# A change to a kernel

A Trainium2 kernel in Tile for eight cores. Each change is traced through the code before it is run; then its result is given, and at the end why.

## The inputs

From the reference program:

~~~python
D_MODEL = 1024
BATCH = 1
SEQ = 512
DEPTH = 2
GRID_W = 64
CTX_LEN = 256
N_MIXERS = 2
N_HEADS = 16
HEAD_DIM = D_MODEL // N_HEADS
NA_KH = 8
NA_KW = 16
SWA_KV_HEADS = 4
SWA_GROUP = N_HEADS // SWA_KV_HEADS
SWA_WINDOW = 128
SWA_BLOCK = 128
D_FF = 4 * D_MODEL
ROPE_BASE = 10000.0
NORM_EPS = 1e-6
NEG_INF = -1e30
N_NA_LAYERS = (DEPTH + 1) // 2
N_SWA_LAYERS = DEPTH // 2
kernel_name = "hybrid_natten_swa_prefix_dit"
_drawn_inputs = setup_float32
def setup_float32(seed: int = 0) -> dict:
    key = jax.random.key(0)
    ks = jax.random.split(key, 24)
    f = jnp.float32
    d = D_MODEL
    kv_w = SWA_KV_HEADS * HEAD_DIM
    def nrm(k, shape, scale):
        return jax.random.normal(k, shape, f) * scale
    return {
        "x": nrm(ks[0], (BATCH, SEQ, d), 1.0),
        "c": nrm(ks[1], (BATCH, d), 1.0),
        "ctx": nrm(ks[2], (BATCH, CTX_LEN, d), 1.0),
        "c_ctx": nrm(ks[3], (d,), 1.0),
        "ada_w": nrm(ks[4], (DEPTH, d, 6 * d), 0.5 * d ** -0.5),
        "ada_b": nrm(ks[5], (DEPTH, 6 * d), 0.02),
        "g_mix": 1.0 + nrm(ks[6], (DEPTH, d), 0.02),
        "g_mlp": 1.0 + nrm(ks[7], (DEPTH, d), 0.02),
        "mlp_w1": nrm(ks[8], (DEPTH, d, D_FF), d ** -0.5),
        "mlp_w2": nrm(ks[9], (DEPTH, D_FF, d), D_FF ** -0.5),
        "na_wqkv": nrm(ks[10], (N_NA_LAYERS, d, 3 * d), d ** -0.5),
        "na_q_gain": 1.0 + nrm(ks[11], (N_NA_LAYERS, HEAD_DIM), 0.02),
        "na_k_gain": 1.0 + nrm(ks[12], (N_NA_LAYERS, HEAD_DIM), 0.02),
        "na_rpb": nrm(ks[13], (N_NA_LAYERS, N_HEADS, 2 * NA_KH - 1, 2 * NA_KW - 1), 0.1),
        "na_wo": nrm(ks[14], (N_NA_LAYERS, d, d), d ** -0.5),
        "swa_wqkv": nrm(ks[15], (N_SWA_LAYERS, d, d + 2 * kv_w), d ** -0.5),
        "swa_q_gain": 1.0 + nrm(ks[16], (N_SWA_LAYERS, HEAD_DIM), 0.02),
        "swa_k_gain": 1.0 + nrm(ks[17], (N_SWA_LAYERS, HEAD_DIM), 0.02),
        "swa_sink": nrm(ks[18], (N_SWA_LAYERS, N_HEADS), 0.5),
        "swa_wo": nrm(ks[19], (N_SWA_LAYERS, d, d), d ** -0.5),
    }
def setup_float32(seed=0):
    import zlib
    import numpy as np
    out = dict(_drawn_inputs(seed))
    spreads = {}
    factors = {'g_mix': 8.0,
     'g_mlp': 4.422,
     'na_q_gain': 8.0,
     'na_k_gain': 8.0,
     'na_rpb': 8.0,
     'swa_q_gain': 8.0,
     'swa_k_gain': 8.0,
     'swa_sink': 8.0}
    for name, (base, spread) in spreads.items():
        noise = np.random.default_rng([zlib.crc32(name.encode()), seed]).standard_normal(out[name].shape)
        drawn = base * np.exp(spread * noise) if base else spread * noise
        out[name] = __import__('jax').numpy.asarray(drawn.astype(out[name].dtype))
    for name, factor in factors.items():
        out[name] = (out[name] * factor).astype(out[name].dtype)
    return out
def setup_inputs():
    return {k: jnp.asarray(v).astype(jnp.bfloat16) for k, v in setup_float32(0).items()}
~~~

## The kernel

This version passes the check below. Parts that the changes do not touch are left out, as marked.

~~~python
import numpy as np
import ml_dtypes
from concourse import mybir
import concourse.bass as bass
BF = mybir.dt.bfloat16
F32 = mybir.dt.float32
FR = mybir.dt.float32r
I32 = mybir.dt.int32
AF = mybir.ActivationFunctionType
ALU = mybir.AluOpType
AX = mybir.AxisListType
G8 = [list(range(8))]
ALL = ("core_a", "core_b", "hbm")
EPS = 1e-6
NEG = -1e30
MAGIC = 1597463007
def input_shard_spec():
    return {
        "c": (None, ALL),
        "c_ctx": (ALL,),
        "ada_w": (None, ALL, None),
        "na_rpb": (None, ALL, None, None),
        "na_wo": (None, None, ALL),
        "swa_wo": (None, None, ALL),
        "swa_sink": (None, ALL),
        "mlp_w1": (None, None, ALL),
        "mlp_w2": (None, ALL, None),
    }
def _consts():
    ident = np.eye(128, dtype=np.float32)
    rev = ident[::-1].copy()
    kc = np.arange(32)[None, :, None]
    p = np.arange(128)[::-1]
    ci = (p // 8)[:, None, None]
    m = np.zeros((128, 3, 32, 8), np.float32)
    for t, (c0, k0) in enumerate(((0, 0), (16, 8), (48, 32))):
# ... lines 37 to 40 left out
        m[:, t] = np.broadcast_to(np.where(ok, 0.0, NEG), (128, 32, 8))
    q = np.arange(128)[:, None]
    k = np.arange(128)[None, :]
    lo = np.where(k >= q, 0.0, NEG)
    up = np.where(k <= q, 0.0, NEG)
# ... lines 46 to 49 left out
    inv = 10000.0 ** (-np.arange(16, dtype=np.float32) / 16)
    ang = np.stack([row[:, None] * inv, col[:, None] * inv], 1).astype(np.float32)
    cos, sin = np.cos(ang), np.sin(ang)
    c2 = np.stack([cos, cos], 2).reshape(4, 128, 64)
# ... lines 54 to 56 left out
def kernel(tc, ins, outs):
    nc = tc.nc
    V, S, P, T = nc.vector, nc.scalar, nc.gpsimd, nc.tensor
    out = outs[0]
    pid = nc.sync.partition_id()
    big_np, rope_np = _consts()
    big_d = nc.inline_tensor(big_np, name="kbig")
    rope_d = nc.inline_tensor(rope_np, name="krope")
    from contextlib import ExitStack
    with ExitStack() as es:
        ET = mybir.EngineType
# ... lines 68 to 73 left out
        def sb(shape, dt, name=None):
            cnt[0] += 1
            return pool.tile(shape, dt, name=name or f"t{cnt[0]}")
        def wk(shape, dt, tag, bufs=2):
            cnt[0] += 1
            return work.tile(shape, dt, name=f"w{cnt[0]}", tag=tag, bufs=bufs)
        def tg(shape, dt, tag):
            cnt[0] += 1
            return pool.tile(shape, dt, name=f"g{cnt[0]}", tag=tag)
        def ps(shape, dt=F32):
            cnt[0] += 1
            return psp.tile(shape, dt, name=f"p{cnt[0]}", tag="ps")
        def psS(dt=F32):
            cnt[0] += 1
            return pss.tile([128, 1024], dt, name=f"s{cnt[0]}", tag="S")
        narrow = [False]
        held = [None]
        def aux():
            return ps([128, 512]) if narrow[0] else psS()
        def after(inst, dep):
            tc.add_manual_dep(inst.ins, dep.ins.name, mybir.DependencyInfo(
                mybir.DependencyClass.Sync, mybir.DependencyReason.DATA), reason="load order")
        def bcast(dst, src, pat, stream, kind="repeat"):
            with tc.collective(replica_groups=G8, shared_outs=[dst], sems=1, stream=stream) as cc:
                (recv,) = cc.sems
                inc = cc.remote_dma_broadcast_einops(dst, src, remote_sem=recv, **{kind: pat})
                return cc.wait_inc(recv, inc, acquire=[dst])
        AGP = "R p f -> S p R f"
        A2AP = "R p S f -> S p R f"
# ... lines 103 to 112 left out
        xt = {c: tg([128, 2, 1024], BF, "re" + c) for c in "CAB"}
        nc.sync.dma_start(out=vc[0:1, :], in_=ins["c"][:, :])
        nc.scalar.dma_start(out=vc[1:2, :], in_=ins["c_ctx"][:].rearrange("(a f) -> a f", a=1))
        nc.sync.dma_start(out=adaw0[:, 0:2048], in_=ins["ada_w"][0, :, 0:2048])
        nc.scalar.dma_start(out=big[:, 0:256], in_=big_d[:, 0:256])
        nc.scalar.dma_start(out=vecA[0:16, :], in_=ada_b[0, 0:2048].rearrange("(a f) -> a f", f=128))
# ... lines 119 to 122 left out
        for row, nm in ((16, "na_q_gain"), (17, "na_k_gain")):
            for hh in range(2):
                P.dma_start(out=vec[row:row + 1, hh * 64:hh * 64 + 64], in_=ins[nm][:, :])
        nc.sync.dma_start(out=xt["C"][:], in_=ins["ctx"][0].rearrange("(j p) f -> p j f", p=128))
        def wq_load(m):
            return nc.sync.dma_start(out=wq0[:, :, m * 128:m * 128 + 128],
                                     in_=ins["na_wqkv"][0].rearrange("(k p) f -> p k f", p=128)[:, :, bass.ds(pid * 128 + m * 1024, 128)])
        wq_load(0)
# ... lines 131 to 153 left out
        p0g = bcast(part0G[:], part0[:].rearrange("p i v -> p (i v)"), AGP, "m")
        after(wq_load(2), p0)
        for i, c in enumerate("AB"):
            xv = ins["x"][0].rearrange("(r c) f -> c r f", c=64)
            for j in range(2):
                c0 = i * 32 + j * 16
                nc.sync.dma_start(out=xt[c][:, j, :], in_=xv[c0:c0 + 16])
        X = sb([128, 2, 272], BF, "X")
        P.memset(X[:], 0.0)
        for c in range(16):
            src = bass.AP(ins["na_rpb"], 0, [[31, 8], [465, 2], [1, 248]])
            nc.sync.dma_start(out=X[c * 8:c * 8 + 8, :, 16 - c:264 - c], in_=src)
        nc.sync.dma_start(out=big[:, 256:], in_=big_d[:, 256:])
        sinkr = sb([1, 2], BF, "sinkr")
        nc.sync.dma_start(out=sinkr[:], in_=ins["swa_sink"][:, :])
        gb = sb([128, 2, 64], BF, "gb")
        nc.sync.dma_start(out=gb[:, 0, :], in_=ins["swa_q_gain"][0, :].partition_broadcast(128))
        nc.sync.dma_start(out=gb[:, 1, :], in_=ins["swa_k_gain"][0, :].partition_broadcast(128))
        rope = sb([128, 2, 4, 64], F32, "rope")
        nc.sync.dma_start(out=rope[:].rearrange("p a b c -> p (a b c)"), in_=rope_d[:, :])
        chain = [p0g, p0g]
        def chained(inst, depth=2):
            after(inst, chain[-depth])
            chain.append(inst)
        chained(nc.sync.dma_start(out=adaw0[:, 2048:4096], in_=ins["ada_w"][0, :, 2048:4096]))
        chained(nc.sync.dma_start(out=adaw0[:, 4096:6144], in_=ins["ada_w"][0, :, 4096:6144]))
        wo, w1, w2 = {}, {}, {}
        def load_layer(i):
            depth = 2 - i
            wo[i] = sb([128, 8, 128], BF)
            w1[i] = sb([128, 8, 512], BF) if i == 0 else tg([128, 8, 512], BF, "whi0")
            w2[i] = sb([128, 4, 1024], BF) if i == 0 else tg([128, 4, 1024], BF, "whi1")
            chained(nc.sync.dma_start(out=wo[i][:], in_=ins["na_wo" if i == 0 else "swa_wo"][0].rearrange("(k p) f -> p k f", p=128)), depth)
            w1v = ins["mlp_w1"][i].rearrange("(k p) f -> p k f", p=128)
            w2v = ins["mlp_w2"][i].rearrange("(k p) f -> p k f", p=128)
            for q in range(2):
                chained(nc.sync.dma_start(out=w1[i][:, q * 4:q * 4 + 4, :], in_=w1v[:, q * 4:q * 4 + 4, :]), depth)
            for q in range(2):
                chained(nc.sync.dma_start(out=w2[i][:, q * 2:q * 2 + 2, :], in_=w2v[:, q * 2:q * 2 + 2, :]), depth)
        load_layer(0)
        uG = {"C": tg([128, 8, 256], BF, "ugC"), "L": tg([128, 8, 512], BF, "ugL")}
        ms0 = {"C": sb([128, 2], F32), "L": sb([128, 4], F32)}
        def x_in(c, key, t0, g, ev):
            pt = psS(BF)
            for e in range(2):
                for j in range(2):
                    T.transpose(pt[:, e * 256 + j * 128:e * 256 + j * 128 + 128], xt[c][:, j, (g * 2 + e) * 128:(g * 2 + e) * 128 + 128], idb)
            dst = uG[key][:, g * 2:g * 2 + 2, t0 * 128:t0 * 128 + 256]
            src = pt[:, 0:512].rearrange("p (e t) -> p e t", e=2)
            if ev is V:
                V.tensor_copy(dst, src)
            else:
                S.copy(dst, src)
        def x_sq(c, key, t0):
            for j in range(2):
                sq = wk([128, 1024], BF, "sq", 1)
                S.activation(sq[:], xt[c][:, j, :], AF.Square, accum_out=ms0[key][:, t0 + j:t0 + j + 1])
        SQ = {}
        def ssq_send(c):
            pq = aux()[:, 0:2]
            for j in range(2):
                T.matmul(pq[:, j:j + 1], SQ[c][:, j * 128:j * 128 + 128], onesc[:], start=True, stop=True)
            def post():
                own_ = sb([128, 2], F32)
                V.tensor_copy(own_[:], pq)
                allq = sb([128, 8, 2], F32)
                bcast(allq[:], own_[:], AGP, "q" + c)
                QQ[c] = allq
            return post
# ... lines 223 to 235 left out
        def stats_b(st, keep=0):
            nt = st["nt"]
            pr = aux()
            for j in range(nt):
                T.matmul(pr[0:2, j * 128:j * 128 + 128], st["st2"][:, j, :], idb, start=True, stop=True)
            for _ in range(keep):
                T.matmul(pr[:, 512:768], idb, big[:, 0:256], start=True, stop=True)
            rows = sb([2, nt * 128], BF)
            st["rows"] = rows
            return lambda: S.copy(rows[:], pr[0:2, 0:nt * 128])
        def st_a(c):
            ms = sb([128, 2], F32)
            V.tensor_reduce(ms[:], QQ[c][:].rearrange("p r j -> p j r"), AX.X, ALU.add)
            ST[c] = stats_a(ms, 2, VV[c])
        def st_b(c, keep=0):
            return stats_b(ST[c], keep)
        QQ, ST = {}, {}
        VV = {"C": 1, "A": 0, "B": 0}
# ... lines 254 to 268 left out
        def brow_a(shG, w, width):
            nb = width // 128
            pb = aux()
            for m in range(nb):
                for k in range(8):
                    T.matmul(pb[:, m * 2:m * 2 + 2], w[:, k, m * 128:m * 128 + 128], shG[:, k, :], start=(k == 0), stop=(k == 7))
            col = sb([128, 2 * nb], BF)
            return (col, nb), lambda: V.tensor_copy(col[:], pb[:, 0:2 * nb])
        def brow_b(cn):
            col, nb = cn
            pb = aux()
            for m in range(nb):
                T.matmul(pb[0:2, m * 128:m * 128 + 128], col[:, m * 2:m * 2 + 2], idb, start=True, stop=True)
            r = sb([2, nb * 128], BF)
            return r, lambda: S.copy(r[:], pb[0:2, 0:nb * 128])
        def do(f):
            p = f()
            if p:
                p()
        whi, wlo = {}, {}
        def fold(v):
            whi[v] = tg([128, 8, 384], BF, f"whi{v}")
            wlo[v] = tg([128, 8, 256], BF, f"wlo{v}")
            for k in range(8):
                if v == 1 and k % 2 == 0:
                    S.activation(whi[v][:, k, :], wq0[:, k, :], AF.Copy, scale=a0[:, k, v:v + 1])
                else:
                    V.tensor_scalar(whi[v][:, k, :], wq0[:, k, :], a0[:, k, v:v + 1], None, ALU.mult)
        def fold_lo(v):
            for k in range(8):
                V.scalar_tensor_tensor(wlo[v][:, k, :], wq0[:, k, 0:256], a0[:, k, v:v + 1], whi[v][:, k, 0:256], ALU.mult, ALU.subtract)
# ... lines 300 to 316 left out
        def own_mods2(layer, rec, js):
            vT = vBT[:]
            nm = len(js)
            md = sb([128, nm, 2], F32)
            V.tensor_reduce(md[:].rearrange("p m v -> p (m v)"), rec[:].rearrange("p r f -> p f r"), AX.X, ALU.add)
            V.tensor_tensor(md[:], md[:], vT[:, layer * 6 + js[0]:layer * 6 + js[-1] + 1].unsqueeze(2).to_broadcast([128, nm, 2]), ALU.add)
            for mi, j in enumerate(js):
                own[layer, j] = md[:, mi, :]
        def amul(layer, j, grow):
            a = sb([128, 2], F32)
            V.tensor_scalar(a[:], own[layer, j], 1.0, vBT[:, grow - 24:grow - 23], ALU.add, ALU.mult)
            return a
        def gather_sh(lst, stream):
            n = len(lst)
            s_ = sb([128, n, 2], F32)
            for i, (l, j) in enumerate(lst):
                V.tensor_copy(s_[:, i, :], own[l, j])
            g = sb([128, 8, n * 2], F32)
            bcast(g[:], s_[:].rearrange("p n v -> p (n v)"), AGP, stream)
            return g
        def gather_sh2(g, n):
            res = []
            for i in range(n):
                b = sb([128, 8, 2], BF)
                V.tensor_copy(b[:], g[:, :, i * 2:i * 2 + 2])
                res.append(b)
            return res
        gqk = sb([128, 1], F32, "gqk")
        vBT = sb([128, 18], F32, "vBT")
        def vec_t():
            vps = psS(BF)
            T.transpose(vps[:, 0:18], vec[:], idb[0:18, 0:18])
            V.tensor_copy(vBT[:], vps[:, 0:18])
            V.scalar_tensor_tensor(gqk[:], vBT[:, 16:17], 0.125, vBT[:, 17:18], ALU.mult, ALU.mult)
        def warm(n):
            w = held[0] or aux()
            for _ in range(n):
                T.matmul(w[:, 0:256], idb, big[:, 0:256], start=True, stop=True)
        QB = {}
# ... lines 356 to 360 left out
        def qkv0_hi(c, v, tiles, zs, ks):
            for k in ks:
                for z, j in zip(zs, tiles):
                    T.matmul(z[:], uG[c][:, k, j * 128:j * 128 + 128], whi[v][:, k, :], start=(k == 0), stop=False)
        def qkv0_lo(c, v, tiles, zs, ks):
            for k in ks:
                for z, j in zip(zs, tiles):
                    T.matmul(z[:, 0:256], uG[c][:, k, j * 128:j * 128 + 128], wlo[v][:, k, :], start=False, stop=False)
        def qkv0_b(c, zs, tiles):
            st = sx[c]
            for i, j in enumerate(tiles):
                T.matmul(zs[i][:], st["rows"][:, j * 128:j * 128 + 128], b0[:], start=False, stop=True)
        def qkv0_fin(c, zs, tiles, late=False):
# ... lines 374 to 385 left out
            def post():
                qns = []
                for i, j in enumerate(tiles):
                    qn = wk([128, 256], FR, "qn", 4)
                    qns.append(qn)
                    V.tensor_tensor(qn[:].rearrange("p (h d) -> p h d", h=4), zs[i][:, 0:256].rearrange("p (h d) -> p h d", h=4),
                                    rq[:, i * 4:i * 4 + 4].unsqueeze(2).to_broadcast([128, 4, 64]), ALU.mult)
                for i, j in enumerate(tiles):
                    S.activation(Vt[c, j][:], zs[i][:, 256:384], AF.Copy, scale=st["rstd"][:, j:j + 1])
                QB["q"] = qns
                return qns
            return post if late else post()
        def qkv0_tr(c, qns, tiles):
            pt = aux()
            for i, qn in enumerate(qns):
                T.matmul(pt[:, i * 128:i * 128 + 128], qn[:, 0:128], idr[:], start=True, stop=True)
                T.matmul(pt[:, 256 + i * 128:384 + i * 128], qn[:, 128:256], idr[:], start=True, stop=True)
            tok = slice(tiles[0] * 128, tiles[0] * 128 + 256)
            def post():
                S.activation(qT[c][:, tok], pt[:, 0:256], AF.Copy, scale=gqk[:])
                V.tensor_copy(kT[c][:, tok], pt[:, 256:512])
            return post
        ucnt = [0]
        class Unit:
            def __init__(self, smm, n, vts, po, hh, post, o=0):
                self.o = o
                self.smm, self.n, self.vts, self.po, self.hh, self.post = smm, n, vts, po, hh, post
                self.i = ucnt[0]
                ucnt[0] += 1
            def s(self):
                self.sp = psS()
                self.smm(self.sp)
            def mx(self):
                self.nm = wk([128, 1], F32, "nm", 4)
                V.reduce_max(self.nm[:], self.sp[:, self.o:self.o + self.n], AX.X, negate=True)
                self.pr = wk([128, 641], BF, "pr", 3)
                self.l = wk([128, 1], F32, "l", 4)
                S.activation(self.pr[:, 0:self.n], self.sp[:, self.o:self.o + self.n], AF.Exp, bias=self.nm[:], accum_out=self.l[:])
            def norm(self):
                w = len(self.vts) * 128
                V.reciprocal(self.l[:], self.l[:])
                self.pn = wk([128, 640], BF, "pn", 3)
                V.tensor_scalar(self.pn[:, 0:w], self.pr[:, 0:w], self.l[:], None, ALU.mult)
            def tr(self):
                w = len(self.vts) * 128
                tp = ps([128, w], BF)
                for t in range(len(self.vts)):
                    T.transpose(tp[:, t * 128:t * 128 + 128], self.pn[:, t * 128:t * 128 + 128], idb)
                self.PT = wk([128, 640], BF, "PT", 4)
                if self.i % 4:
                    S.copy(self.PT[:, 0:w], tp[:])
                else:
                    V.tensor_copy(self.PT[:, 0:w], tp[:])
            def pv(self):
                hh = self.hh
                if hh == 0:
                    self.po.append(ps([128, 128]))
                po = self.po[0]
                for t, vt in enumerate(self.vts):
                    T.matmul(po[hh * 64:hh * 64 + 64, :], vt, self.PT[:, t * 128:t * 128 + 128], start=(t == 0), stop=(t == len(self.vts) - 1))
        def run_units(us, fills, lag, hold):
# ... lines 447 to 471 left out
            narrow[0] = False
            held[0] = None
        oT = {c: sb([128, 256], BF, "oT" + c) for c in "CAB"}
        oG = {}
        def ag_o(c):
            oG[c] = tg([128, 8, 256], BF, "re" + c)
            bcast(oG[c][:], oT[c][:], AGP, c)
        def ev_o(c, b, last):
            def f(po):
                V.tensor_copy(oT[c][:, b * 128:b * 128 + 128], po[:])
                if last:
                    ag_o(c)
            return f
        def units_ctx():
            us = []
            for b in range(2):
                po = []
                for hh in range(2):
                    hs = slice(hh * 64, hh * 64 + 64)
                    def smm(sp, hs=hs, b=b):
                        T.matmul(sp[:, 0:256], qT["C"][hs, b * 128:b * 128 + 128], kT["C"][hs, :], start=True, stop=True)
                    us.append(Unit(smm, 256, [Vt["C", j][:, hs] for j in range(2)], po, hh, ev_o("C", b, b == 1) if hh else None))
            return us
        def units_lat():
            us = []
            for b in range(4):
# ... lines 498 to 500 left out
                for hh in range(2):
                    hs = slice(hh * 64, hh * 64 + 64)
                    def smm(sp, hs=hs, b=b, hh=hh, w0=w0):
                        q = qT["L"][hs, b * 128:b * 128 + 128]
                        T.matmul(sp[:, 0:256], rev, Bt[:, hh, (0, 1, 1, 2)[b], :], start=True, stop=False)
                        T.matmul(sp[:, 0:256], q, kT["L"][hs, w0:w0 + 256], start=False, stop=True)
                        T.matmul(sp[:, 256:512], q, kT["C"][hs, :], start=True, stop=True)
                    us.append(Unit(smm, 512, [t[:, hs] for t in (*vl, Vt["C", 0], Vt["C", 1])], po, hh,
                                   ev_o("AB"[b // 2], b % 2, b % 2 == 1) if hh else None))
            return us
        warm(10)
# ... lines 512 to 518 left out
        do(lambda: stats_b(sx["C"]))
        c0, cp = brow_a(sh0, wq0, 384)
        cp()
        fold_lo(0)
        zA = [ps([128, 384]) for _ in range(2)]
        for g in range(4):
            qkv0_hi("L", 0, (0, 1), zA, (2 * g, 2 * g + 1))
            if g == 0:
                b0, cp = brow_b(c0)
                cp()
            if g == 1:
                qkv0_b("C", zC, (0, 1))
# ... lines 531 to 541 left out
        HB = lambda ks: qkv0_hi("L", 0, (2, 3), zB, ks)
        LB = lambda ks: (lambda: qkv0_lo("L", 0, (2, 3), zB, ks))
# ... lines 544 to 551 left out
        def fin_b():
            qkv0_b("L", zB, (2, 3))
            return qkv0_fin("L", zB, (2, 3), True)
        def tr_b():
            do(lambda: qkv0_tr("L", QB["q"], (2, 3)))
            for i, s_ in enumerate((64, 192, 320)):
                a, b = s_ // 128, s_ // 128 + 1
                P.tensor_copy(Vs[i][0:64, :], Vt["L", a][64:128, :])
                P.tensor_copy(Vs[i][64:128, :], Vt["L", b][0:64, :])
        def mods_0():
            QB["rec"] = own_mods(0, adaw0, [2, 3, 4, 5], "m")
        Bt = sb([128, 2, 3, 256], BF, "Bt")
        for hh in range(2):
            for t, base in ((0, 16), (1, 8), (2, 0)):
                xv = bass.AP(X[:].tensor, X[:, hh, base:base + 1].offset, [list(X[:].ap[0]), [1, 32], [31, 8]])
                P.tensor_tensor(Bt[:, hh, t, :].rearrange("p (k r) -> p k r", r=8), xv,
                                big[:, 512 + t * 256:768 + t * 256].rearrange("p (k r) -> p k r", r=8), ALU.add)
        a_mlp0, g0, sh_m0 = [None], [None], [None]
        def mods0_a():
            own_mods2(0, QB["rec"], [2, 3, 4, 5])
            a_mlp0[0] = amul(0, 4, 38)
            g0[0] = gather_sh([(0, 3)], "m")
        def mods0_b():
            sh_m0[0] = gather_sh2(g0[0], 1)[0]
        hin = {"C": xTo["C"][:], "A": xTo["L"][:, 0:256], "B": xTo["L"][:, 256:512]}
        H, HID, PART, REC, T2 = {}, {}, {}, {}, {}
        def put_u(c, u):
            g = tg([128, 8, 256], BF, "ug" + c)
            bcast(g[:], u[:], AGP, c)
            uG[c] = g
        def put_sq(c, hn):
            SQ[c] = wk([128, 256], BF, "sqs", 2)
            S.activation(SQ[c][:], hn, AF.Square)
        def send_u(c, hn, a, v):
            u = tg([128, 256], BF, "us" + c)
            S.activation(u[:], hn, AF.Copy, scale=a[:, v:v + 1])
            put_u(c, u)
            put_sq(c, hn)
        GA = {}
        def wo_u(c, layer, a):
            v = VV[c]
            if layer not in GA:
                GA[layer] = sb([128, 2], F32)
                V.tensor_tensor(GA[layer][:], own[layer, 2], a[:], ALU.mult)
# ... lines 596 to 600 left out
            def post():
                u = tg([128, 256], BF, "us" + c)
                V.scalar_tensor_tensor(u[:], py[:], GA[layer][:, v:v + 1], ha[:], ALU.mult, ALU.add)
                put_u(c, u)
                hn = sb([128, 256], FR if layer else F32)
                V.scalar_tensor_tensor(hn[:], py[:], own[layer, 2][:, v:v + 1], hin[c], ALU.mult, ALU.add)
                H[c] = hn
                put_sq(c, hn[:])
            return post
        PZ = {}
        def mlp1_k(c, layer, ms):
            for m in ms:
                if m % 2 == 0:
                    PZ[c] = ps([128, 512])
                pz = PZ[c, m] = PZ[c][:, m % 2 * 256:m % 2 * 256 + 256]
                ms_ = slice(m * 128, m * 128 + 128)
                for k in range(8):
                    T.matmul(pz, w1[layer][:, k, ms_], uG[c][:, k, :], start=(k == 0 and m % 2 == 0), stop=False)
        def mlp1_b(c, layer, brows, ms):
            if c not in HID or HID[c][1] != layer:
                HID[c] = (tg([128, 4, 256], BF, "hi" + c), layer)
            hid = HID[c][0]
            for m in ms:
                T.matmul(PZ[c, m], brows[:, m * 128:m * 128 + 128], ST[c]["rows"][:], start=False, stop=(m % 2 == 1))
            def post():
                for m in ms:
                    rl = wk([128, 256], F32, "rl", 3)
                    S.activation(rl[:], PZ[c, m], AF.Relu)
                    V.tensor_tensor(hid[:, m, :], rl[:], rl[:], ALU.mult)
            return post
        def mlp1(c, layer, brows, ms):
            mlp1_k(c, layer, ms)
            return mlp1_b(c, layer, brows, ms)
        def mlp2(c, layer, s2s):
            hid = HID[c][0]
# ... lines 636 to 638 left out
            for s2 in s2s:
                pz = ps([128, 512])
                for e in range(2):
                    s_ = s2 * 2 + e
                    for m in range(4):
                        T.matmul(pz[:, e * 256:e * 256 + 256], w2[layer][:, m, s_ * 128:s_ * 128 + 128], hid[:, m, :], start=(m == 0), stop=(m == 3))
                dst = part[:, s2 * 2:s2 * 2 + 2, :].rearrange("p s f -> p (s f)")
                if s2 % 2:
                    V.tensor_copy(dst, pz[:])
                else:
                    S.copy(dst, pz[:])
        def a2a(c, layer):
            rec = tg([128, 8, 256], BF, "re" + c)
            bcast(rec[:], PART[c][:], A2AP, c, kind="rearrange")
            REC[c] = rec
            t2_make(c, layer)
        def t2_make(c, layer):
            pr2 = psS()
            for j in range(2):
                T.matmul(pr2[:, j * 128:j * 128 + 128], ST[c]["r2"][:, j:j + 1].to_broadcast([128, 128]), idr[:], start=True, stop=True)
            t2 = tg([128, 256], F32, "t2" + c)
            S.activation(t2[:], pr2[:, 0:256], AF.Copy, scale=own[layer, 5][:, VV[c]:VV[c] + 1])
            T2[c] = t2
        def red_mm(c, wide=False):
            py = psS()[:, 0:256] if wide else ps([128, 256])[:]
            for r in range(8):
                T.matmul(py, idb, REC[c][:, r, :], start=(r == 0), stop=(r == 7))
            return py
        def red(c):
            py = red_mm(c)
            tmp = wk([128, 256], F32, "rt", 3)
            V.tensor_tensor(tmp[:], py, T2[c][:], ALU.mult)
            return tmp
        bm = {}
        def bm0():
            bm[0], cp = brow_b(bm["c"])
            return cp
        def bm0_a():
            bm["c"], cp = brow_a(sh_m0[0], w1[0], 512)
            return cp
        mods_0()
        run_units(units_ctx() + units_lat(), {
# ... lines 681 to 689 left out
            9: [bm0, lambda: ssq_send("C"), lambda: warm(4)],
            10: [lambda: mlp1_k("C", 0, (0,))],
            11: [lambda: st_a("C"), lambda: mlp1_k("C", 0, (1,))],
            12: [lambda: do(lambda: st_b("C")), lambda: wo_u("A", 0, a_mlp0[0])],
            13: [lambda: mlp1_b("C", 0, bm[0], (0, 1)), lambda: mlp1("C", 0, bm[0], (2, 3))],
        }, 2, 2)
        a_mlp0 = a_mlp0[0]
        adaw1 = tg([128, 6144], BF, "adaw")
        wq1 = tg([128, 8, 256], BF, "wlo1")
        for q in range(3):
            chained(nc.sync.dma_start(out=adaw1[:, q * 2048:q * 2048 + 2048], in_=ins["ada_w"][1, :, q * 2048:q * 2048 + 2048]), 1)
        wv = ins["swa_wqkv"][0].rearrange("(k p) f -> p k f", p=128)
        chained(nc.sync.dma_start(out=wq1[:, :, 0:128], in_=wv[:, :, bass.ds(pid * 128, 128)]), 1)
        nc.sync.dma_start(out=wq1[:, :, 128:192], in_=wv[:, :, bass.ds((pid // 2) * 64 + 1024, 64)])
        nc.sync.dma_start(out=wq1[:, :, 192:256], in_=wv[:, :, bass.ds((pid // 2) * 64 + 1280, 64)])
        load_layer(1)
        do(lambda: wo_u("B", 0, a_mlp0))
# ... lines 707 to 710 left out
        st_a("A")
        mlp1_k("A", 0, (0,))
        do(lambda: st_b("A"))
        mlp1_k("A", 0, (1,))
        do(lambda: mlp1_b("A", 0, bm[0], (0, 1)))
        do(lambda: ssq_send("B"))
        do(lambda: mlp1("A", 0, bm[0], (2, 3)))
        gbq = sb([128, 2, 64], F32, "gbq")
        P.tensor_scalar(gbq[:, 0, :], gb[:, 0, :], 0.125, None, ALU.mult)
        P.tensor_copy(gbq[:, 1, :], gb[:, 1, :])
        rA = sb([128, 4, 3, 64], F32, "rA")
# ... lines 722 to 732 left out
        HP = {}
        def h_pre(c):
            ha = wk([128, 256], F32, "ha")
            S.activation(ha[:], H[c][:], AF.Copy, scale=a_mix1[:, 0:1])
            t2a = wk([128, 256], F32, "t2a")
            S.activation(t2a[:], T2[c][:], AF.Copy, scale=a_mix1[:, 0:1])
            HP[c] = ha, t2a
# ... lines 740 to 763 left out
        a2a("A", 0)
        mlp1_k("B", 0, (0,))
        do(lambda: st_b("B"))
        mlp1_k("B", 0, (1,))
        do(lambda: mlp1_b("B", 0, bm[0], (0, 1)))
        own_mods2(1, rec1, [0, 1, 2, 3, 4, 5])
        a_mix1 = amul(1, 1, 37)
        a_mlp1 = amul(1, 4, 39)
        g1 = gather_sh([(1, 0), (1, 3)], "m")
        send_u("C", hC[:], a_mix1, 1)
        do(lambda: mlp1("B", 0, bm[0], (2, 3)))
        do(lambda: ssq_send("C"))
        h_pre("A")
# ... lines 777 to 789 left out
        ZC, FC = [], {}
        def qkv1c_k():
            for j in range(2):
                z = ps([128, 128])
                ZC.append(z)
                tok = slice(j * 128, j * 128 + 128)
                for k in range(8):
                    T.matmul(z[:], uG["C"][:, k, tok], wq1[:, k, 128:256], start=(k == 0), stop=False)
        def qkv1c_b():
            for j in range(2):
                T.matmul(ZC[j][:], ST["C"]["rows"][:, j * 128:j * 128 + 128], b_q1[:, 128:256], start=False, stop=True)
        def qkv1c_fin():
            stC = ST["C"]
            ssc = wk([128, 2], F32, "ssc")
            rq = wk([128, 2], F32, "rqc")
            for j in range(2):
                sq = wk([128, 64], F32, "csq")
                S.activation(sq[:], ZC[j][:, 0:64], AF.Square, accum_out=ssc[:, j:j + 1])
            for j in range(2):
                S.activation(ssc[:, j:j + 1], ssc[:, j:j + 1], AF.Ln, bias=stC["epsms"][:, j:j + 1], scale=1.0 / 64)
            S.activation(rq[:], ssc[:], AF.Exp, scale=-0.5)
            for j in range(2):
                S.activation(Vc[j][:], ZC[j][:, 64:128], AF.Copy, scale=stC["rstd"][:, j:j + 1])
            FC["rq"] = rq
        def qkv1c_fin2():
            rq = FC["rq"]
            kns = []
            for j in range(2):
                kn = wk([128, 2, 64], FR, "kn")
                V.scalar_tensor_tensor(kn[:], ZC[j][:, 0:64].unsqueeze(1).to_broadcast([128, 2, 64]), rq[:, j:j + 1],
                                       gbq[:, 1, :].unsqueeze(1).to_broadcast([128, 2, 64]), ALU.mult, ALU.mult)
                kns.append(kn)
            FC["kn"] = kns
        def qkv1c_tr():
            pt = psS()
            for j in range(2):
                T.matmul(pt[:, j * 128:j * 128 + 128], FC["kn"][j][:].rearrange("p a d -> p (a d)"), idr[:], start=True, stop=True)
            return lambda: V.tensor_copy(kcT[:], pt[:, 0:256])
        ZS, FQ = {}, {}
        def qkv1_mm(c, js=(0, 1)):
            ZS.setdefault(c, [])
            for j in js:
                z = ps([128, 256])
                ZS[c].append(z)
                tok = slice(j * 128, j * 128 + 128)
                for k in range(8):
                    T.matmul(z[:], uG[c][:, k, tok], wq1[:, k, :], start=(k == 0), stop=False)
        def qkv1_rot(c, ci):
            st, zs = ST[c], ZS[c]
            ss = wk([128, 2, 3], F32, "ss1")
            ln = wk([128, 2, 3], F32, "ln1")
            rq = wk([128, 6], F32, "rq1")
            sw = lambda ap, s_: ap.rearrange("p (ha s f) -> p ha s f", s=2, f=16)[:, :, s_, :]
            t1s = []
            for j in range(2):
                T.matmul(zs[j][:], st["rows"][:, j * 128:j * 128 + 128], b_q1[:], start=False, stop=True)
            def squares(j):
                for h_ in range(3):
                    sq = wk([128, 64], F32, "qsq1", 3)
                    S.activation(sq[:], zs[j][:, h_ * 64:h_ * 64 + 64], AF.Square, accum_out=ss[:, j, h_:h_ + 1])
            def rotate(j):
                t1 = wk([128, 192], F32, "rt1", 4)
                t2 = wk([128, 192], F32, "rt2", 4)
                jj = ci * 2 + j
                V.tensor_tensor(t1[:], zs[j][:, 0:192], rA[:, jj].rearrange("p h d -> p (h d)"), ALU.mult)
                for s_ in range(2):
                    V.tensor_tensor(sw(t2[:], s_), sw(zs[j][:, 0:192], 1 - s_), sw(rB[:, jj].rearrange("p h d -> p (h d)"), s_), ALU.mult)
                V.tensor_tensor(t1[:], t1[:], t2[:], ALU.add)
                t1s.append(t1)
            squares(1)
            rotate(0)
            squares(0)
            rotate(1)
            for j in (1, 0):
                S.activation(ln[:, j, :], ss[:, j, :], AF.Ln, bias=st["epsms"][:, j:j + 1], scale=1.0 / 64)
            S.activation(rq[:], ln[:].rearrange("p a b -> p (a b)"), AF.Exp, scale=-0.5)
            FQ[c] = (t1s, rq)
        def qkv1_norm(c):
            st, zs = ST[c], ZS[c]
            t1s, rq = FQ[c]
            qks = [wk([128, 4, 64], FR, "qk1", 4) for _ in range(2)]
            t3 = lambda j: t1s[j][:].rearrange("p (h d) -> p h d", h=3)
            V.tensor_tensor(qks[0][:, 0:2], t3(0)[:, 0:2], rq[:, 0:2].unsqueeze(2).to_broadcast([128, 2, 64]), ALU.mult)
            for h_ in range(2):
                S.activation(qks[1][:, h_], t3(1)[:, h_], AF.Copy, scale=rq[:, 3 + h_:4 + h_])
            V.tensor_scalar(qks[0][:, 2:4], t3(0)[:, 2:3].to_broadcast([128, 2, 64]), rq[:, 2:3], None, ALU.mult)
            V.tensor_scalar(qks[1][:, 2:4], t3(1)[:, 2:3].to_broadcast([128, 2, 64]), rq[:, 5:6], None, ALU.mult)
            FQ[c] = qks
        def qkv1_v(c):
            st, zs = ST[c], ZS[c]
            vvs = []
            for j in range(2):
                vv = wk([128, 64], BF, "vv", 4)
                S.activation(vv[:], zs[j][:, 192:256], AF.Copy, scale=st["rstd"][:, j:j + 1])
                vvs.append(vv)
            FQ[c] = (FQ[c], vvs)
        def qkv1_tr(c, ci, pt, pv_):
            qks, vvs = FQ[c]
            for j in range(2):
                qkf = qks[j][:].rearrange("p a d -> p (a d)")
                T.matmul(pt[:, j * 128:j * 128 + 128], qkf[:, 0:128], idr[:], start=True, stop=True)
                T.matmul(pt[:, 256 + j * 128:256 + j * 128 + 128], qkf[:, 128:256], idr[:], start=True, stop=True)
                T.transpose(pv_[0:64, j * 128:j * 128 + 128], vvs[j][:], idb)
            nat = lambda ap: ap.rearrange("p (r c) -> p r c", r=8)[:, :, ci * 32:ci * 32 + 32]
            src = lambda ap: ap.rearrange("p (c r) -> p r c", r=8)
            def post():
                S.copy(nat(q1T[:]), src(pt[:, 0:256]))
                V.tensor_copy(nat(k1T[:]), src(pt[:, 256:512]))
                S.copy(nat(v1T[:]), src(pv_[0:64, 0:256]))
            return post
        qkv1c_k()
        cq1, cp = brow_a(sh_q1, wq1, 256)
        cp()
        do(lambda: st_b("C"))
        qkv1_mm("A", (0,))
        b_q1, cp = brow_b(cq1)
        cp()
        qkv1_mm("A", (1,))
        qkv1c_b()
        h_pre("B")
        st_a("A")
        qkv1c_fin()
        h_next("B", 1)
        do(lambda: st_b("A", 12))
        qkv1c_fin2()
        do(lambda: ssq_send("B"))
        do(qkv1c_tr)
        qkv1_rot("A", 0)
        warm(6)
        st_a("B")
        qkv1_mm("B")
        qkv1_norm("A")
        do(lambda: st_b("B"))
        qkv1_v("A")
        qkv1_rot("B", 1)
        do(lambda: qkv1_tr("A", 0, ps([128, 512]), ps([128, 256], BF)))
        qkv1_norm("B")
        qkv1_v("B")
        warm(18)
        do(lambda: qkv1_tr("B", 1, psS(), ps([128, 256], BF)))
        warm(8)
        def v_nat():
            pt = ps([128, 4, 64], BF)
            for t in range(4):
                T.transpose(pt[:, t, :], v1T[:, t * 128:t * 128 + 128], idb[0:64, 0:64])
            return lambda: V.tensor_copy(V1[:], pt[:])
        hin = {"A": h1[:, 0:256], "B": h1[:, 256:512]}
        oT = {"A": sb([128, 256], BF, "o1A"), "B": sb([128, 256], BF, "o1B")}
        def units1(js):
            us = []
            for j in js:
                lo, hi = max(0, j - 1), min(3, j + 1)
                w = (hi - lo + 1) * 128
                po = []
                for hh in range(2):
                    hs = slice(hh * 64, hh * 64 + 64)
                    def smm(sp, hs=hs, j=j, hh=hh, lo=lo, hi=hi, w=w):
                        q = q1T[hs, j * 128:j * 128 + 128]
                        o = 512 - w
                        T.matmul(sp[:, o:512], q, k1T[hs, lo * 128:hi * 128 + 128], start=True, stop=False)
                        if j > 0:
                            T.matmul(sp[:, o:o + 128], idb, mlo, start=False, stop=(j == 3))
                        if j < 3:
                            T.matmul(sp[:, 384:512], idb, mup, start=False, stop=True)
                        T.matmul(sp[:, 512:768], q, kcT[hs, :], start=True, stop=True)
                        T.matmul(sp[:, 768:769], onesr[:], sinkr[:, hh:hh + 1], start=True, stop=True)
                    vts = [V1[:, t, :] for t in range(lo, hi + 1)] + [Vc[0][:], Vc[1][:]]
                    us.append(Unit(smm, w + 257, vts, po, hh, ev_o("AB"[j // 2], j % 2, j % 2 == 1) if hh else None, 512 - w))
            return us
        def bm1():
            bm[1], cp = brow_b(bm["c"])
            cp()
        def bm1_a():
            bm["c"], cp = brow_a(sh_m1, w1[1], 512)
            return cp
        run_units(units1((0, 1, 2, 3)), {
            0: [v_nat, lambda: warm(12)],
            1: [lambda: warm(6)],
            2: [lambda: warm(4)],
            3: [lambda: warm(3)],
            4: [lambda: warm(3)],
            5: [lambda: warm(2), bm1_a],
            6: [lambda: warm(2)],
            7: [bm1, lambda: wo_u("A", 1, a_mlp1)],
            8: [lambda: warm(6)],
            9: [lambda: do(lambda: ssq_send("A")), lambda: warm(6)],
        }, 2, 0)
        b_m1 = bm[1]
        mlp1_k("A", 1, (0, 1, 2))
        st_a("A")
        do(lambda: st_b("A"))
        do(lambda: wo_u("B", 1, a_mlp1))
        do(lambda: mlp1_b("A", 1, b_m1, (0, 1)))
        mlp1_k("A", 1, (3,))
        do(lambda: mlp1_b("A", 1, b_m1, (2, 3)))
        do(lambda: ssq_send("B"))
        mlp2("A", 1, (0, 1))
        st_a("B")
        mlp2("A", 1, (2, 3))
        a2a("A", 1)
        mlp1_k("B", 1, (0,))
        do(lambda: st_b("B"))
        mlp1_k("B", 1, (1,))
        do(lambda: mlp1_b("B", 1, b_m1, (0, 1)))
        do(lambda: mlp1("B", 1, b_m1, (2, 3)))
        def mlp2_h(h):
            hid = HID["B"][0]
            part = tg([128, 8, 128], BF, ("ugB", "ugA")[h])
            for s4 in range(2):
                pz = ps([128, 512])
                for e in range(4):
                    s_ = s4 * 4 + e
                    for m in range(4):
                        T.matmul(pz[:, e * 128:e * 128 + 128], w2[1][:, m, s_ * 128:s_ * 128 + 128], hid[:, m, h * 128:h * 128 + 128], start=(m == 0), stop=(m == 3))
                dst = part[:, s4 * 4:s4 * 4 + 4, :].rearrange("p s f -> p (s f)")
                if s4:
                    S.copy(dst, pz[:])
                else:
                    V.tensor_copy(dst, pz[:])
            rec = tg([128, 8, 128], BF, ("reB", "reC")[h])
            bcast(rec[:], part[:], A2AP, "B" if h else "C", kind="rearrange")
            REC["B", h] = rec
        def final_0(hc):
            pt = psS()
            T.matmul(pt[:, 0:128], hc, idr[:], start=True, stop=False)
            return pt
        def final_1(rec, t2, n, tag):
            py = ps([128, n])
            for r in range(8):
                T.matmul(py[:], idb, rec[:, r, :], start=(r == 0), stop=(r == 7))
            hf = tg([128, n], BF, tag)
            V.tensor_tensor(hf[:], py[:], t2, ALU.mult)
            return hf
        def final_2(hf, pt, hc, nj, t0, ftag, tag, stream):
            T.matmul(pt[:, 0:128], hf[:, 0:128], idb, start=False, stop=True)
            if nj == 2:
                T.matmul(pt[:, 128:256], hc, idr[:], start=True, stop=False)
                T.matmul(pt[:, 128:256], hf[:, 128:256], idb, start=False, stop=True)
            fin = tg([128, nj, 128], BF, ftag)
            cp = V.tensor_copy(fin[:].rearrange("p j f -> p (j f)"), pt[:, 0:nj * 128])
            fg = tg([128, nj, 8, 128], BF, tag)
            bcast(fg[:], fin[:], "R p j f -> S p j R f", stream)
            return cp, lambda q=nc.sync: q.dma_start(out=out[0, t0:t0 + nj * 128, :].rearrange("(j p) f -> p j f", p=128),
                                                 in_=fg[:].rearrange("p j r f -> p j (r f)"))
        hA, hB = H["A"], H["B"]
        fA = final_1(REC["A"], T2["A"][:], 256, "usA")
        pA = final_0(hA[:, 0:128])
        t2_make("B", 1)
        mlp2_h(0)
        _, out_a = final_2(fA, pA, hA[:, 128:256], 2, 0, "hiC", "wlo0", "A")
        mlp2_h(1)
        pB = [final_0(hB[:, h * 128:h * 128 + 128]) for h in range(2)]
        for h in range(2):
            fB = final_1(REC["B", h], T2["B"][:, h * 128:h * 128 + 128], 128, ("usB", "usC")[h])
            cp, out_b = final_2(fB, pB[h], None, 1, 256 + h * 128, ("hiA", "hiB")[h], ("ugC", "ugL")[h], "C" if h else "B")
            out_b()
        after(out_a(nc.scalar), cp)
~~~

## The check

Each version is built for the chip and then run in the instruction-level simulator with its race detector on. The run must end, and the outputs must be finite and agree with the reference within bounds. A version can fail by a data race, a semaphore race, a deadlock, NaN or inf, wrong values, a read of memory that it has not written, or a refusal by the build. The simulator fills memory that was never written with NaN and refuses most reads of bytes that still belong to an earlier tile. Tile gives a tile its slot at its first write; tiles of one tag take their slots in the order in which the code first writes them, while other ready work may be reordered; a deadlock over slots is found when the kernel is built. The race detector takes semaphore waits and drains, with what follows from them, as order. Queue order serves between TensorE's matmuls and transposes, except in the row-tile case below; on another engine it does not order a compute instruction's write after an earlier compute instruction's read, whatever the distance. It also counts as data races, when nothing orders them, two engines on one PSUM bank and 32-partition quadrant, reads included; two matmuls from different row tiles of one tiling mode into one bank and quadrant; and two Pool instructions in which different Q7 cores both read or both write the same 16 partitions, the cores being counted from each operand's start partition. A wait on an engine's compute instruction covers its earlier compute instructions. Most reads of SBUF or PSUM bytes last written under another tensor's name are refused, padding included.

## Change 1, to the kernel above

~~~diff
--- before.py
+++ after.py
@@ -991,7 +991,6 @@
         do(lambda: st_b("B"))
         mlp1_k("B", 1, (1,))
         do(lambda: mlp1_b("B", 1, b_m1, (0, 1)))
-        do(lambda: mlp1("B", 1, b_m1, (2, 3)))
         def mlp2_h(h):
             hid = HID["B"][0]
             part = tg([128, 8, 128], BF, ("ugB", "ugA")[h])
@@ -1003,12 +1002,13 @@
                         T.matmul(pz[:, e * 128:e * 128 + 128], w2[1][:, m, s_ * 128:s_ * 128 + 128], hid[:, m, h * 128:h * 128 + 128], start=(m == 0), stop=(m == 3))
                 dst = part[:, s4 * 4:s4 * 4 + 4, :].rearrange("p s f -> p (s f)")
                 if s4:
-                    S.copy(dst, pz[:])
+                    last = S.copy(dst, pz[:])
                 else:
                     V.tensor_copy(dst, pz[:])
             rec = tg([128, 8, 128], BF, ("reB", "reC")[h])
             bcast(rec[:], part[:], A2AP, "B" if h else "C", kind="rearrange")
             REC["B", h] = rec
+            return last
         def final_0(hc):
             pt = psS()
             T.matmul(pt[:, 0:128], hc, idr[:], start=True, stop=False)
@@ -1029,18 +1029,25 @@
             cp = V.tensor_copy(fin[:].rearrange("p j f -> p (j f)"), pt[:, 0:nj * 128])
             fg = tg([128, nj, 8, 128], BF, tag)
             bcast(fg[:], fin[:], "R p j f -> S p j R f", stream)
-            return cp, lambda q=nc.sync: q.dma_start(out=out[0, t0:t0 + nj * 128, :].rearrange("(j p) f -> p j f", p=128),
-                                                 in_=fg[:].rearrange("p j r f -> p j (r f)"))
+            def store(j, dep=None):
+                d = nc.sync.dma_start(out=out[0, t0 + j * 128:t0 + j * 128 + 128, :], in_=fg[:, j, :, :].rearrange("p r f -> p (r f)"))
+                if dep is not None:
+                    after(d, dep)
+            return cp, store
+        mlp1_k("B", 1, (2,))
         hA, hB = H["A"], H["B"]
         fA = final_1(REC["A"], T2["A"][:], 256, "usA")
+        mlp1_k("B", 1, (3,))
+        do(lambda: mlp1_b("B", 1, b_m1, (2, 3)))
         pA = final_0(hA[:, 0:128])
+        _, out_a = final_2(fA, pA, hA[:, 128:256], 2, 0, "hiC", "wlo0", "A")
         t2_make("B", 1)
         mlp2_h(0)
-        _, out_a = final_2(fA, pA, hA[:, 128:256], 2, 0, "hiC", "wlo0", "A")
-        mlp2_h(1)
+        out_a(0)
+        lst = mlp2_h(1)
+        out_a(1, lst)
         pB = [final_0(hB[:, h * 128:h * 128 + 128]) for h in range(2)]
         for h in range(2):
             fB = final_1(REC["B", h], T2["B"][:, h * 128:h * 128 + 128], 128, ("usB", "usC")[h])
             cp, out_b = final_2(fB, pB[h], None, 1, 256 + h * 128, ("hiA", "hiB")[h], ("ugC", "ugL")[h], "C" if h else "B")
-            out_b()
-        after(out_a(nc.scalar), cp)
+            out_b(0)
~~~

### Trace

1. Hunks, in the diff's order.
- Hunk 1 removes `do(lambda: mlp1("B", 1, b_m1, (2, 3)))`, the second half of B's first MLP matmul (tag "ps", `HID["B"]`).
- Hunk 2 names the ScalarE copy of the `s4 == 1` trip `last`, and `mlp2_h` returns it.
- Hunk 3 replaces the DMA lambda of `final_2` by `store(j, dep=None)`, one 128-row store on nc.sync with an optional manual edge.
- The same hunk re-adds B's MLP half as `mlp1_k("B", 1, (2,))`, then `final_1` for A, then `mlp1_k("B", 1, (3,))` and `mlp1_b`.
- It moves A's `final_2` ahead of `t2_make("B", 1)` and `mlp2_h(0)`. Its tags are "hiC" and "wlo0", its stream "A".
- It issues `out_a(0)` after `mlp2_h(0)`, `out_a(1, lst)` after `mlp2_h(1)`, and `out_b(0)` in the loop. The store on nc.scalar with its edge to `cp` goes.

2. Is the split accumulation still one correct group? For m=2, `PZ[c] = ps([128, 512])` makes a full 2 KiB bank and `pz` is columns 0:256. At k=0 `start` is true, which clears the bank's bits; k=1..7 accumulate. Then `final_1` runs eight matmuls into `py = ps([128, n])`, a different tile. PSUM tiles are padded to a bank, so its `start=(r == 0)` clears another bank. For m=3, `PZ["B"]` is still the same tile, since `final_1` never touches that dictionary. Its `start=(k == 0 and m % 2 == 0)` is false, so k=0 finds clear bits in columns 256:512 and overwrites. The Trainium skill's PSUM page states this: a matmul without the first flag overwrites where the bit is clear and adds where it is set. Then `mlp1_b` adds `brows[:, 256:384]` and `brows[:, 384:512]` times `ST["B"]["rows"]`, with the stop on m=3. Sums are complete and the bank is not cleared in between.

3. Do B's hidden rows all exist before `mlp2_h(0)` reads them? Rows 0 and 1 come from the retained `mlp1_b("B", 1, b_m1, (0, 1))`, which sets `HID["B"] = (tile, 1)`. The second call meets `HID[c][1] == layer`, keeps that tile, and its `post`, run by `do`, writes `hid[:, 2, :]` and `hid[:, 3, :]`. `hid` is looked up when `mlp2_h` is called, after these. It reads m=0..3 for token halves 0:128 and 128:256. All four were written under one name: closed by `do(lambda: mlp1_b("B", 1, b_m1, (2, 3)))` standing above `mlp2_h(0)`.

4. Can the "ps" slots cycle? The first writes come in the order PZ(2,3), `py`, then the `pz` of `mlp2_h`. While PZ is held, `py` needs one more slot. It is freed by `V.tensor_tensor(hf[:], py[:], t2, ALU.mult)`, whose inputs are `REC["A"]` and `T2["A"]`, both made in `a2a("A", 1)` earlier. PZ is freed by the two Relus, which need only m=2, m=3 and the bias matmuls. Nothing there awaits a later "ps" tile. Two live slots suffice, and `zA` together with `zC` already holds more.

5. Can the "S" slots cycle? Old order: pA, the t2 tile, pB[0], pB[1]; pA lived past the t2 tile. New order is the same, but `cp = V.tensor_copy(...)` reads pA out before `t2_make` is reached. The t2 tile frees on its activation. pB[0] and pB[1] are live together as before. The maximum is no larger than in the old text.

6. Is `pt` of A complete in the new place? `final_0` writes columns 0:128 with start, no stop. `final_2` adds `hf[:, 0:128]`, then starts columns 128:256. That start clears bits for the whole bank, but columns 0:128 are finished and data is kept. It then adds `hf[:, 128:256]`. The TensorE order is the emission order of one accumulation, and `hf` (tag "usA") comes from `final_1` above. Values are unchanged.

7. Do the moved tags overwrite anything live?
- "usA": its last holder is layer 1's `u`, sent in `put_u("A")`; the tile's next first write waits for that send.
- "hiC": layer 0's hidden rows of C, read in layer 0 only.
- "wlo0": `wlo[0]`, read by `qkv0_lo` in layer 0. Its size is 8·256·2 = 4096 bytes; `fg` is 2·8·128·2 = 4096 bytes.
- "ugB" for `part` in `mlp2_h(0)`: the last readers are `mlp1_k("B", 1, (2,))` and `(3,)`, both emitted before.
- "ugA" and "reB"/"reC" keep their place.
No tag has its sequence of first writes changed, since each of these appears once in the moved region.

8. Could the collectives block one another across cores? Streams per call: A's final on "A", `mlp2_h(0)` on "C", `mlp2_h(1)` on "B", then the last two on "B" and "C". Within each stream the order is as before: A has the a2a then the final, C has h=0's exchange then the final of h=1, B the reverse pair. Only the order between streams moves, identically on eight cores. A's send needs `fin`, which needs A's received partials, whose sends every core emitted in `a2a("A", 1)`. No send waits on something that follows it.

9. Does the early store on nc.sync close a cycle? `out_a(0)` waits for peers' pieces of `fg`; each peer emits that send before its own `out_a(0)`. `out_a(1, lst)` waits besides for the ScalarE copy in `mlp2_h(1)`. That copy needs `pz`, `hid` and the "ugA" slot, all local and emitted earlier; it needs no later sync DMA. The edge points backwards in the trace and the copy needs nothing from the store or behind it, so there is no loop.

10. Is `last` usable? `for s4 in range(2)`: trip 0 takes the VectorE branch, trip 1 sets `last`. It is bound at the return. `after` needs `.ins` from an engine instruction, the interface already used with `cp` and DMAs; ScalarE's copy is an ordinary instruction.

11. Are the stores right? `fg[:, j, :, :]` is [128, 8, 128], rearranged to [128, 1024]. For A, j=0 goes to rows 0:128 and j=1 to 128:256. B's have t0 = 256 and 384 with j=0: rows 256:384 and 384:512. Every row is written once. The read follows `cc.wait_inc(recv, inc, acquire=[dst])` through Tile's tracking of `fg`. The dropped edge to `cp` carried order of issue only: `fg` is not `fin`'s source data in need of it.

12. Bank conflicts: could ScalarE's Relu on PZ meet TensorE's work of `final_0`? These are different tiles, hence different banks; within PZ Tile serializes engines of one bank. DMA never touches PSUM.

13. Weighing: the omitted lines (`stats_a`, `mlp2`, `wo_u`, `run_units`) are not altered. No step ended in a fault. The riskiest new access is the m=3 accumulation after `final_1`'s start flags, closed by `pz = PZ[c, m] = PZ[c][:, m % 2 * 256:m % 2 * 256 + 256]` being its own bank. The forecast is that the version will end with the same values and pass.

Verdict before the run: it passes the check (chance of passing: 90 in 100).

### Result

The version passed the check.

## Why change 1 passed

A near version deadlocked:

~~~text
concourse.bass_interp.DeadlockException: Deadlock detected!
Tile p397_1834 (needed by I-1835, InstMatmult from kernel.py::836) is waiting for a slot of tag 'ps' of pool 'ps' (bufs=4); all of that tag's slots are held by p347_1629, p388_1778, p389_1787, p394_1820.
If the tiles on a line above must be live at the same time, raise bufs= for their tag or give some of them another tag.
Core 0, ins I-1836, InstMatmult from kernel.py::836 deadlocked waiting for instruction I-1835, InstMatmult from kernel.py::836 to start in instruction I-1836
Core 0, ins I-1837, InstMatmult from kernel.py::836 deadlocked waiting for instruction I-1836, InstMatmult from kernel.py::836 to start in instruction I-1837
[cut]
~~~

From that version to this one:

~~~diff
--- before.py
+++ after.py
@@ -1035,4 +1035,5 @@
                     after(d, dep)
             return cp, store
+        mlp1_k("B", 1, (2,))
         hA, hB = H["A"], H["B"]
         fA = final_1(REC["A"], T2["A"][:], 256, "usA")
~~~

`mlp1_b` takes its tile from a dictionary: `T.matmul(PZ[c, m], ...)`. Only `mlp1_k` sets those keys, and a fresh tile comes only from `if m % 2 == 0: PZ[c] = ps([128, 512])`. The split therefore holds only if m=2 runs first. `mlp1_k("B", 1, (2,))` does that: it rebinds `PZ["B"]` and `PZ["B", 2]` to a fresh bank, and `mlp1_k("B", 1, (3,))` fills its second half.

The near version lacks only that line. Its `mlp1_b("B", 1, b_m1, (2, 3))` then finds `PZ["B", 2]` left from layer 0's `mlp1("B", 0, bm[0], (2, 3))`. That tile keeps an accessor at the end of layer 1, so its slot cannot be released. In the message p347 must be this tile: adding the one line ends the deadlock, and of the "ps" tiles first written before p397 this is the only one whose accessors that line changes.

Counting names back from p397 through `brow_b`, `stats_b` and `brow_a` makes p397 A's second `qkv1_mm` tile, p394 the first, and p388 and p389 the two `ZC` tiles. All four slots (`bufs=4`) are taken. The `ZC` tiles are finished by `qkv1c_b`, which stands after p397's matmuls, and `tc.manual_schedule` keeps PE in the written order, so nothing moves. Without the stale holder the same point needs exactly four slots. The slot limit is in the message; the dictionary rule is in the code.

The trace in hindsight. The forecast was right. Step 2 decided it: "For m=2, `PZ[c] = ps([128, 512])` makes a full 2 KiB bank". Step 4 added a slot count for the tail only. Neither step asked what `PZ["B", 2]` held before, the layer-0 tile, and that is the risk the near run shows.

Step 11 is false in "carried order of issue only": `after` records `mybir.DependencyClass.Sync`, so the removed edge held A's store until B's last copy was done; no data needed it. Step 13 is false in naming the slice line as what closes the risk by "being its own bank": that line only slices, and `PZ[c] = ps([128, 512])` under `m % 2 == 0` makes the bank.

Step 4 is loose in giving `REC["A"]` as an input of the `V.tensor_tensor` that frees `py`: that instruction reads `py` and `T2["A"]`, and `REC["A"]` feeds the matmuls that fill `py`. The slot argument stands.

Step 4's remark on `zC` and step 8 lean partly on left-out lines. The pass settles the doubts on slots when the kernel is built, and those on streams in the simulator only; on a chip, not run.

To carry over. When a call that fills cached tiles is split or moved, check that every key read later is rebound first. A stale key from an earlier layer that is still read later keeps that layer's tile and its slot alive, and the deadlock can surface far ahead of the edited lines.
